# A change to a kernel

A Trainium2 kernel in raw Bass. Each change is traced through the code before it is run; then its result is given, and at the end why.

## The inputs

From the reference program:

~~~python
D_MODEL = 1024
BATCH = 1
SEQ = 512
DEPTH = 2
CHUNK = 64
Q_BLOCK = 128
MEM_LEN = 256
MLA_HEADS = 8
QK_NOPE_DIM = 64
QK_ROPE_DIM = 32
V_HEAD_DIM = 64
Q_LORA_RANK = 256
KV_LORA_RANK = 256
MLA_WIDTH = MLA_HEADS * V_HEAD_DIM
CONV_WIDTH = D_MODEL - MLA_WIDTH
CONV_TAPS = 31
IN_COLS = Q_LORA_RANK + KV_LORA_RANK + QK_ROPE_DIM + 2 * CONV_WIDTH
XA_HEADS = 4
XA_HEAD_DIM = D_MODEL // XA_HEADS
FFN_HIDDEN = ((8 * D_MODEL + 3 * 256 - 1) // (3 * 256)) * 256
ALPHA = (2.0 * DEPTH) ** 0.25
BETA = (8.0 * DEPTH) ** -0.25
ROPE_BASE = 10000.0
LN_EPS = 1e-5
RMS_EPS = 1e-6
DEPTH_2 = 1
HEAD_DIM = 64
ATTN_PAIRS = ((128, 1), (512, 4), (2048, 16))
ATTN_GROUPS = 3
ATTN_HEADS_PER_GROUP = 8
ATTN_BLOCK = 64
ROPE_THETA = 10000.0
RET_HEADS = 8
RET_QK_DIM = 64
RET_V_DIM = 128
RET_CHUNK = 128
MOE_GROUPS = 8
MOE_EXPERTS_PER_GROUP = 8
MOE_N_EXPERTS = MOE_GROUPS * MOE_EXPERTS_PER_GROUP
MOE_TOP_K = 2
MOE_HIDDEN = 512
MOE_BLOCK = 128
NORM_EPS = 1e-6
def setup_inputs(seed=0):
    out = dict(first_inputs(seed))
    for name, value in second_inputs(seed + 1).items():
        if name != "x":
            out[name + "_2"] = value
    return out
def setup_inputs(seed=0):
    import zlib
    import numpy as np
    out = dict(_drawn_inputs(seed))
    spreads = {}
    factors = {'mix_b_in': 4.368,
     'mla_q_norm': 8.0,
     'mla_kv_norm': 8.0,
     'conv_dw_b': 3.391,
     'conv_norm_g': 4.239,
     'conv_norm_b': 5.552,
     'norm_mix_w_2': 2.918,
     'b_branch_gate_2': 8.0,
     'ret_gn_w_2': 5.31,
     'norm_moe_w_2': 2.952,
     'moe_b_group_2': 6.906,
     'moe_b_expert_2': 7.187,
     'norm_final_w_2': 2.786}
    for name, (base, spread) in spreads.items():
        noise = np.random.default_rng([zlib.crc32(name.encode()), seed]).standard_normal(out[name].shape)
        drawn = base * np.exp(spread * noise) if base else spread * noise
        out[name] = jnp.asarray(drawn.astype(out[name].dtype))
    for name, factor in factors.items():
        out[name] = (out[name] * factor).astype(out[name].dtype)
    return out
~~~

## The kernel

This version passes the check below. Parts that the changes do not touch are left out, as marked.

~~~python
from contextlib import ExitStack, nullcontext
import numpy as np
import concourse.bass as bass
from concourse import mybir
F32 = mybir.dt.float32
F32R = mybir.dt.float32r
I32 = mybir.dt.int32
BF16 = mybir.dt.bfloat16
F16 = mybir.dt.float16
ALU = mybir.AluOpType
ACT = mybir.ActivationFunctionType
AX = mybir.AxisListType
P = 128
S = 512
NT = S // P
D = 1024
KD = D // P
DEPTH = 2
BANK = 512
MEM = 256
MT = MEM // P
HEADS, NOPE, ROPE, VDIM = 8, 64, 32, 64
# ... lines 23 to 37 left out
DIL = 4
# ... lines 39 to 41 left out
EXPERTS = GROUPS * PER_GROUP
EH = 512
CAP = 64
MORE = (2 * S - CAP) // CAP
BLOCKS = EXPERTS + MORE
OUTS = 3
# ... lines 48 to 56 left out
SLOT = KD * BANK // 2
WORK = 119 * 256
# ... lines 59 to 65 stand in the diff
        return self
class Lane:
    def __init__(self, net, name, engine):
        self.net, self.name, self.engine = net, name, engine
        self.seen, self.count, self.stage, self.latest, self.cursor = {}, 0, None, (None, 0), 0
    def begin(self, stage):
        self.stage, self.count = stage, 0
    def wait_ge(self, semaphore, value):
        if value and self.seen.get(semaphore, 0) < value:
            self.seen[semaphore] = value
            if self.engine is not None:
                self.engine.wait_ge(self.net.handles[semaphore], value)
    def tick(self, *mark):
        semaphore = f"{self.stage}_{self.name}_done"
        self.count += 1
        self.latest = (semaphore, self.count)
        self.net.note(mark, self.latest)
        return self.net.handles.get(semaphore), 1
    def lands(self, semaphore, *mark):
        self.net.landed[semaphore] = self.net.landed.get(semaphore, 0) + 16
        self.net.note(mark, (semaphore, self.net.landed[semaphore]))
        return self.net.handles.get(semaphore), 16
    def also(self, *mark):
        self.net.note(mark, self.latest)
    def own(self):
        return self.latest
    def matmul(self, *a, **k):
        return self.engine.matmul(*a, **k) if self.engine is not None else Nothing()
    def transpose(self, *a, **k):
        return self.engine.transpose(*a, **k) if self.engine is not None else Nothing()
    def activation(self, *a, **k):
        return self.engine.activation(*a, **k) if self.engine is not None else Nothing()
# ... lines 98 to 101 left out
    def tensor_tensor(self, *a, **k):
        return self.engine.tensor_tensor(*a, **k) if self.engine is not None else Nothing()
    def scalar_tensor_tensor(self, *a, **k):
        return self.engine.scalar_tensor_tensor(*a, **k) if self.engine is not None else Nothing()
# ... lines 106 to 113 left out
    def bn_stats(self, *a, **k):
        return self.engine.bn_stats(*a, **k) if self.engine is not None else Nothing()
    def bn_aggr(self, *a, **k):
        return self.engine.bn_aggr(*a, **k) if self.engine is not None else Nothing()
    def memset(self, *a, **k):
        return self.engine.memset(*a, **k) if self.engine is not None else Nothing()
    def dma_start(self, *a, **k):
        return self.engine.dma_start(*a, **k) if self.engine is not None else Nothing()
    def indirect_dma_start(self, *a, **k):
# ... lines 123 to 130 stand in the diff
    def take(self, e, *product):
        n, mark = self.free.pop(0)
        if mark is not None:
            e.wait_ge(*self.net.at(*mark))
        self.net.bank_of[product] = n
        return self.net.psum[n]
    def give(self, product, *mark):
        self.free.append((self.net.bank_of[product], mark))
class Net:
    def __init__(self, nc, ctx, a, result):
        self.nc, self.ctx, self.a, self.result = nc, ctx, a, result
        self.handles, self.marks, self.landed, self.bank_of = {}, {}, {}, {}
# ... lines 143 to 152 left out
    def at(self, *mark):
        return self.marks.get(mark, (None, 0)) if self.counting else self.marks[mark]
    def bank(self, *product):
        return self.psum[self.bank_of[product]] if product in self.bank_of or not self.counting else self.psum[0]
    def semaphores(self):
        for stage in STAGES:
            for lane in LANES:
                if any(v[0] == f"{stage}_{lane}_done" for v in self.marks.values()):
                    self.semaphore(f"{stage}_{lane}_done")
        for name in self.landed:
            self.semaphore(name)
    def semaphore(self, name):
# ... lines 165 to 168 left out
        at = (self.nc.sbuf_base + 31) // 32 * 32
# ... lines 170 to 173 left out
    def rounded(self, x):
        return bass.AP(self.twins[x.tensor.name], x.offset, x.ap)
    def carve_from(self, offset):
        self.taken = offset
    def carve(self, name, *free, parts=P, dt=F32, twin=False):
        n = int(np.prod(free))
        words = -(-(n if dt in (F32, I32) else (n + 1) // 2) // 8) * 8
        at = self.work_at + 4 * self.taken
        self.taken += words
        assert self.taken <= WORK, self.taken / 256
        t = self.nc.alloc_sbuf_tensor_at(name, [parts, n], dt, offset=at)
        if twin:
            self.twins[t.name] = self.nc.alloc_sbuf_tensor_at(f"{name}_rounded", [parts, n], F32R, offset=at)
        v = t[:, :]
        if len(free) == 2:
            v = v.rearrange("p (a b) -> p a b", a=free[0])
        if len(free) == 3:
            v = v.rearrange("p (a b c) -> p a b c", a=free[0], b=free[1])
        if len(free) == 4:
            v = v.rearrange("p (a b c d) -> p a b c d", a=free[0], b=free[1], c=free[2])
        return v
    def memory(self):
# ... lines 196 to 198 left out
        self.x_tok = self.sb("x_tok", [P, NT, D])
# ... lines 200 to 205 left out
        self.gain, self.shift = self.norm_room[:, 0:D], self.norm_room[:, D:2 * D]
# ... lines 207 to 221 left out
        carve, carve_from = self.carve, self.carve_from
# ... lines 223 to 342 left out
        rows_at = self.taken
# ... lines 344 to 353 left out
        self.picks = [carve(f"picks{n}", NT, EXPERTS) for n in range(2)]
# ... lines 355 to 360 left out
        self.slots_in, self.slot_rows = rooms[:, 0:CAP], rooms[:, CAP:3 * CAP].rearrange("b (h c) -> b h c", h=2)
        self.more_f, self.more_i = carve("more_f", MORE + 1), carve("more_i", MORE + 1, dt=I32)
        self.slot_f = [carve(f"slot_f{n}", NT) for n in range(2)]
        self.slot_i = [carve(f"slot_i{n}", NT, dt=I32) for n in range(2)]
        self.moe_gates = [carve(f"moe_gates{n}", NT) for n in range(2)]
        self.assign = carve("assign", 2 * NT)
        self.slot_index, self.slot_order = carve("slot_index", BLOCKS, dt=I32), carve("slot_order", CAP)
        chosen_at = self.taken
# ... lines 369 to 377 stand in the diff
        self.rows = [carve(f"rows{j}", D) for j in range(2)]
        self.xeT = [carve(f"xeT{j}", KD, 2, CAP) for j in range(2)]
        assert self.taken <= merge_tail + KD * S
        carve_from(0)
        carve_from(SLOT)
        self.mT_pair = carve("mT_pair", 2 * SLOT)
        assert self.taken <= ret_at
# ... lines 385 to 394 stand in the diff
        return self.cols[lo:hi, layer * PC_LAYER + c:layer * PC_LAYER + c + n]
    def pieces(self):
        a, plan = self.a, []
        def by_columns(label, w, c0, c1, step=2 * P, wants_split=True):
            for c in range(c0, c1, step):
                plan.append((label, w[:, c:min(c + step, c1)].rearrange("(t p) n -> p t n", p=P), wants_split))
        def by_rows(label, w, k0, k1, c0, c1, wants_split=True, step=SLOT // BANK):
# ... lines 402 to 434 left out
        for half in range(2):
# ... lines 436 to 438 left out
        for half in range(2):
# ... lines 440 to 446 left out
        for half in range(2):
            by_rows("mixer out", a["w_out_2"][0], 0, KD, half * BANK, (half + 1) * BANK)
        self.up_pieces, self.down_pieces, self.dense = {}, {}, len(plan)
        whole = lambda name, ex: (name, a[name][0, ex].rearrange("(p t) n -> p t n", p=P), False)
        for ex in range(EXPERTS):
            for name in ("moe_w1_2", "moe_w3_2"):
                label, w, _ = whole(name, ex)
# ... lines 454 to 458 left out
        self.plan = plan
        self.split_rank, self.split_piece = {}, []
        for n, (_, _, wants_split) in enumerate(plan):
# ... lines 462 to 465 left out
        self.slots = [(f"{i}", s, ()) for i, s in enumerate(self.piece_slots)]
    def add_slot(self, name, slot, *marks):
        self.slots.append((name, slot, marks))
    def piece_flat(self, n):
        _, t, width = self.plan[n][1].shape
# ... lines 471 to 475 left out
    def load_piece(self, e, n):
        name, slot, marks = self.slots[n]
        w = self.plan[n][1]
        for mark in marks:
            e.wait_ge(*self.at(*mark))
        if n == self.up_pieces[EXPERTS - 1]["moe_w3_2"][0]:
            rows = KD // 2
            to = self.expert_piece(n)
            e.dma_start(to[:, 0:rows, :], w[:, 0:rows, :]).then_inc(*e.lands("last_w3_half_landed", "last_half"))
            e.dma_start(to[:, rows:, :], w[:, rows:, :]).then_inc(*e.lands(f"piece_{name}_landed", "landed", n))
            return
        e.dma_start(self.piece_flat(n).rearrange("p (t n) -> p t n", t=w.shape[1]), w).then_inc(*e.lands(f"piece_{name}_landed", "landed", n))
    def split_high(self, e, n):
        before = self.split_rank[n] - 3
        e.wait_ge(*self.at("landed", n))
        if before >= 0:
            e.wait_ge(*self.at("used", self.split_piece[before]))
        e.activation(self.rounded(self.piece_high(n)), self.piece_flat(n), ACT.Copy).then_inc(*e.tick("high", n))
# ... lines 494 to 526 left out
    def release(self, e, n):
        e.also("used", n)
        name, slot, _ = self.slots[n]
# ... lines 530 to 543 left out
    def transposes(self, e, bank, blocks, width=P, lo=0):
        for j, block in enumerate(blocks):
            ins = e.transpose(bank[:, j * width:(j + 1) * width], block, self.ident[lo:lo + width, lo:lo + width])
        return ins
# ... lines 548 to 550 left out
        at = slice(half * S // 2, (half + 1) * S // 2)
        return lambda k: (self.xT[:, k, at], self.xT_low[:, k, at])
    def two_by_halves_pe(self, e, n, banks, key, marks):
        for half in range(2):
# ... lines 555 to 577 left out
    def rows_to_T_act(self, e, key, i, dst, parts=(0, 4)):
# ... lines 579 to 582 left out
    def rows_to_T_dve(self, e, key, i, dst, low, parts=(0, 4)):
# ... lines 584 to 589 left out
        return self.mix_params if key in ("mix0", "mix1") else (self.gain, self.shift)
    def load_norm(self, e, key, g, b, *before):
        if before:
            e.wait_ge(*self.at(*before))
        gain, shift = self.norm_params(key)
# ... lines 595 to 604 left out
    def out_tile_pe(self, e, key, kt, lhs, lhs_ready, half, k0, n, i):
        rows = self.piece_rows(n)
        last = k0 + rows == kt
        bank = self.psum[self.bank_of[key, half, i]] if k0 else self.banks.take(e, key, half, i)
# ... lines 609 to 616 left out
    def project_out_pe(self, e, key, label, kt, lhs, lhs_ready, turned=None, by_tiles=2):
        starts = list(range(0, kt, SLOT // BANK))
        for half in range(2):
# ... lines 620 to 649 left out
    def project_out_dve(self, e, key, label, kt, scale, normed, x_from, after=None, begun=0, late=0):
        pieces = 2 * len(range(0, kt, SLOT // BANK))
        first = max(pieces // 2, 3 if normed else 0)
        for _ in range(begun, first):
# ... lines 654 to 656 left out
        for _ in range(pieces - first - late):
# ... lines 658 to 664 left out
    def norm_dve(self, e, key, i):
        x = self.x_tok[:, i, :]
        gain, shift = self.norm_params(key)
# ... lines 668 to 685 left out
    def setup_act(self, e):
        a = self.a
        e.begin("setup")
        e.dma_start(self.ident[:, :], a["c_ident"]).then_inc(*e.lands("ident_load", "ident_landed"))
# ... lines 690 to 695 left out
        for name, dst, src in (("pos", self.pos_i, a["positions"][0].partition_broadcast(P)),
                               ("freq", self.freq, a["c_freq"]), ("cols", self.cols[:, :], a["cols"]),
                               ("swap_q", self.swap_q[:, :], a["c_swap_q"]), ("mask_q", self.mask_q, a["c_mask_q"])):
            e.dma_start(dst, src).then_inc(*e.lands("setup_loads", "setup_landed", name))
# ... lines 700 to 743 left out
        e.wait_ge(*e.own())
        e.tensor_scalar(self.cos_q, angle, EDGE, -EDGE, ALU.min, ALU.max).then_inc(*e.tick("cos_arg"))
# ... lines 746 to 751 stand in the diff
        return [(key, i, b) for i in range(NT) for b in (0, 4)]
    def mixer_x(self, layer):
        return "xT_in" if layer == 0 else f"xT_ffn{layer - 1}"
    def turn_pe(self, e, layer, g):
        bank = self.banks.take(e, "q_turn", layer, g)
# ... lines 757 to 764 left out
        bank = self.banks.take(e, "q_swap", layer, g)
# ... lines 766 to 770 left out
        bank = self.banks.take(e, "q", layer, h // 2)
# ... lines 772 to 774 left out
        bank = self.banks.take(e, "k", layer, h // 2)
# ... lines 776 to 780 left out
    def turn_act(self, e, layer, g):
        e.wait_ge(*self.at("pe", "q_turn", layer, g))
        e.wait_ge(*(self.at("q_rotated", layer, 4 * g - 1) if g else self.at("kr_rotated", layer)))
        e.activation(self.turn_raw, self.bank("q_turn", layer, g)[:, :], ACT.Copy).then_inc(*e.tick("raw", layer, g))
# ... lines 785 to 789 left out
    def head_act(self, e, layer, h):
# ... lines 791 to 793 left out
        e.activation(self.heads_q[h % 2][0:NOPE, :], self.bank("q", layer, h // 2)[rows, :], ACT.Copy).then_inc(
            *e.tick("q_copied", layer, h))
        e.wait_ge(*self.at("pe", "k", layer, h // 2))
        e.activation(self.heads_k[h % 2][0:NOPE, :], self.bank("k", layer, h // 2)[rows, :], ACT.Copy).then_inc(
# ... lines 798 to 818 left out
    def mixer_pe(self, e, layer):
        e.begin(f"mixer{layer}")
        l, banks, at = layer, self.banks, self.at
        x_key = self.mixer_x(l)
        n = self.pe_piece(e, "latents")
        for i in range(NT):
# ... lines 825 to 827 left out
            self.product(e, bank[:, :], self.x_tile(i), self.piece_cols(n, 0, BANK), KD // 2, last=False).then_inc(
# ... lines 829 to 835 left out
        for i in range(NT):
            e.wait_ge(*self.piece_ready(n))
            self.product(e, self.bank("c", l, i)[:, :], lambda k: self.x_tile(i)(KD // 2 + k),
                         self.piece_cols(n, 0, BANK), KD // 2, first=False).then_inc(*e.tick("pe", "c", l, i, 1))
# ... lines 840 to 859 left out
        bank = banks.take(e, "kr_swap", l)
# ... lines 861 to 889 left out
        for n in range(len(steps) + 3):
# ... lines 891 to 927 left out
            if 3 <= n:
# ... lines 929 to 932 left out
                bank, row = self.bank("y", l, h // 2), (h % 2) * VDIM
# ... lines 934 to 942 left out
        bank = self.banks.take(e, "zT", layer, i)
# ... lines 944 to 1005 left out
        l, at = layer, self.at
# ... lines 1007 to 1092 left out
        l, at = layer, self.at
# ... lines 1094 to 1173 left out
        bank = self.bank("zT", layer, i)
# ... lines 1175 to 1185 left out
        for _ in range(most):
# ... lines 1187 to 1214 left out
        l, banks, at = layer, self.banks, self.at
# ... lines 1216 to 1286 left out
        for _ in range(begun, 2 * len(range(0, kt, SLOT // BANK))):
# ... lines 1288 to 1290 left out
        l, at, a = layer, self.at, self.a
# ... lines 1292 to 1337 left out
        l, at = layer, self.at
# ... lines 1339 to 1394 left out
        for key in (f"mix{layer}", f"cross{layer}"):
# ... lines 1396 to 1399 left out
        l, banks = layer, self.banks
# ... lines 1401 to 1431 left out
        banks = [self.banks.take(e, "a_qk", 0, n) for n in range(2)]
        e.wait_ge(*self.piece_ready(piece))
        for half in range(2):
# ... lines 1435 to 1473 left out
        l, at, a = layer, self.at, self.a
# ... lines 1475 to 1504 left out
        l, at = layer, self.at
# ... lines 1506 to 1548 left out
    def square_act(self, e, i, out_row, key, *ready):
        for mark in ready:
            e.wait_ge(*self.at(*mark))
        e.activation(out_row, self.x_tok[:, i, :], ACT.Square, accum_out=self.small[:, 40 + i:41 + i]).then_inc(
            *e.tick(key, "squared", i))
    def rms_dve(self, e, i, out_row, gain, key, loaded, apart=1):
        self.rms_arg_dve(e, i, key)
        self.rms_row_dve(e, i, out_row, gain, key, loaded, apart)
    def rms_arg_dve(self, e, i, key):
        e.wait_ge(*self.at(key, "squared", i))
        self.root_dve(e, i, 1, self.small[:, 40 + i:41 + i], 1.0 / D, RMS_EPS, key, i)
    def rms_row_dve(self, e, i, out_row, gain, key, loaded, apart=1):
        e.wait_ge(*self.at("root", key, i))
        e.wait_ge(*self.at(*loaded))
        x = self.x_tok[:, i, :]
        if apart > 1:
            out_row = out_row.rearrange("p (t a) -> p t a", t=apart)
            x, gain = (v.rearrange("p (a t) -> p t a", t=apart) for v in (x, gain))
        e.scalar_tensor_tensor(out=out_row, in0=x, scalar=self.root[:, i, 0:1], in1=gain,
                               op0=ALU.mult, op1=ALU.mult).then_inc(*e.tick(key, "rms", i))
# ... lines 1569 to 1573 left out
    def rotate_dve(self, e, pair, n):
        buf = (self.qs, self.ks)[n // NG][pair % 2][:, n % NG, :]
        bank = self.bank("a_qk", pair, n)
# ... lines 1577 to 1579 left out
        for b in range(4):
            to, other = self.swapped(b)
# ... lines 1582 to 1609 left out
        bank, x = self.banks.take(e, "a_v", pair, n), self.x_tile(n)
# ... lines 1611 to 1656 left out
    def items_beside(self, n):
# ... lines 1658 to 1661 left out
        items = [(pair, item) for item in self.pair_items()[lo:hi]]
        return items[:1], items[1:-1], items[-1:]
    def attention_pe(self, e):
# ... lines 1665 to 1668 left out
        for n in range(len(steps) + 1):
# ... lines 1670 to 1674 left out
            last = len(steps) - DIL
# ... lines 1676 to 1713 left out
        bank = self.banks.take(e, "apT", n, 2)
# ... lines 1715 to 1719 left out
        bank = self.banks.take(e, "ay", pair) if r == 0 else self.bank("ay", pair)
# ... lines 1721 to 1734 left out
    def attention_act(self, e):
        e.begin("attention")
        a, at = self.a, self.at
# ... lines 1738 to 1744 left out
        for n in range(len(steps) + 1):
            first, second, others = self.items_beside(n)
            last = len(steps) - DIL
# ... lines 1748 to 1773 left out
        at = 4 * ((2 * n + hh) % 4)
# ... lines 1775 to 1833 left out
    def tokens_by_pe(self, e, label, done):
        for half in range(2):
            for i in range(NT):
                self.banks.take(e, label, half, i)
            for k0 in (0, KD // 2):
                n = self.pe_piece(e, label)
                for i in range(NT):
                    e.wait_ge(*self.piece_ready(n))
                    self.product(e, self.bank(label, half, i)[:, :], lambda k: self.x_tile(i)(k0 + k),
                                 self.piece_cols(n, 0, BANK), KD // 2, first=(k0 == 0), last=(k0 > 0)).then_inc(
# ... lines 1844 to 1849 left out
        bank = self.banks.take(e, "rs", h, j)
# ... lines 1851 to 1858 left out
        banks, at = self.banks, self.at
# ... lines 1860 to 1895 left out
    def retention_act(self, e):
        e.begin("retention")
        a, at = self.a, self.at
        e.wait_ge(*at("pe", "ay", DIL * (AH // 2) - 1))
        for name, dst, src in (("ahead", self.ahead, a["c_ahead"]), ("behind", self.behind, a["c_behind"]),
                               ("cos", self.cos_r, a["c_cos_a"]),
# ... lines 1902 to 1907 stand in the diff
        e.activation(y_, y_, ACT.Exp).then_inc(*e.tick("lg_exp"))
        e.wait_ge(*at("lg_plus"))
        e.activation(l_, u_, ACT.Ln).then_inc(*e.tick("lg_log"))
        for half in range(2):
# ... lines 1912 to 1930 left out
        for half in range(2):
            self.act_piece(e, "retention v")
            self.act_piece(e, "retention v")
            for i in range(NT):
                e.wait_ge(*at("pe", "retention v", half, i, KD // 2))
                e.activation(self.v_r[half][:, i, :], self.bank("retention v", half, i)[:, :],
                             ACT.Copy).then_inc(*e.tick("r_v", half, i))
            if half == 0:
                self.decay_exp_act(e, 4)
        for h in range(RH):
# ... lines 1941 to 1943 left out
            for i in range(NT):
                dst = self.y_ret[:, i, h * RV:(h + 1) * RV]
                e.wait_ge(*at("r_centered", h, i))
                e.activation(dst, dst, ACT.Copy, scale=self.root[:, h % 4, i:i + 1]).then_inc(*e.tick("r_out", h, i))
# ... lines 1948 to 1961 left out
        own = self.table(h)[:, (NT - 1) * P:NT * P]
# ... lines 1963 to 1965 left out
        at = (NT - 1 - j) * P
# ... lines 1967 to 1972 left out
    def retention_dve(self, e):
        e.begin("retention")
        at = self.at
# ... lines 1976 to 1997 left out
        for half in range(2):
            self.dve_piece(e, "retention gate")
            self.dve_piece(e, "retention gate")
            for i in range(NT):
                dst = self.y_ret[:, i, half * BANK:(half + 1) * BANK]
                e.wait_ge(*at("r_gate", half, i))
                e.wait_ge(*at("ret_norm", "gain"))
                e.tensor_tensor(dst, dst, self.gain[:, half * BANK:(half + 1) * BANK], ALU.mult).then_inc(
# ... lines 2006 to 2011 left out
        for label, buf in (("retention q", self.q_r), ("retention k", self.k_r)):
            for c4 in range(4):
# ... lines 2014 to 2017 left out
                for b in range(4):
                    to, other = self.swapped(b)
# ... lines 2020 to 2027 left out
        for half in range(2):
# ... lines 2029 to 2086 left out
        banks, at = self.banks, self.at
        y_of = {"attention": (lambda k: (self.y_attT[:, k, :], self.y_attT_low[k]), NT, [("ay_split", pair) for pair in range(4)]),
                "retention": (lambda k: (self.y_retT[:, k, :], self.y_retT_low[:, k, :]), KD, self.x_marks("y_retT"))}
        for c0, branch in self.merge_groups():
# ... lines 2091 to 2122 left out
        at = self.at
        for c0, branch in self.merge_groups():
# ... lines 2125 to 2145 left out
        at = self.at
        for c0, branch in self.merge_groups():
# ... lines 2148 to 2174 left out
        banks, at = self.banks, self.at
        W = GROUPS + EXPERTS
        bank = banks.take(e, "router")
# ... lines 2178 to 2189 left out
        bank = banks.take(e, "rank")
# ... lines 2191 to 2201 left out
        bank = self.banks.take(e, key)
        for _ in range(count):
# ... lines 2204 to 2207 left out
        bank = self.banks.take(e, "count")
# ... lines 2209 to 2222 left out
        a, at = self.a, self.at
# ... lines 2224 to 2270 left out
    def row(self, x, n):
# ... lines 2272 to 2274 left out
        at = self.at
# ... lines 2276 to 2285 left out
        e.tensor_tensor(logits, self.bank("router")[:, 0:NT * W].rearrange("p (i w) -> p i w", i=NT),
                        self.row(self.router_b, W), ALU.add).then_inc(*e.tick("logits"))
# ... lines 2288 to 2327 left out
        at = self.at
# ... lines 2329 to 2351 left out
        e.tensor_copy(self.more_i, self.more_f).then_inc(*e.tick("more"))
    def gates_dve(self, e):
        at = self.at
# ... lines 2355 to 2367 left out
    def picked_dve(self, e, out, n, by):
        e.wait_ge(*e.own())
        e.tensor_tensor(self.wide, self.picks[n], by, ALU.mult).then_inc(*e.tick())
        e.wait_ge(*e.own())
        e.tensor_reduce(out, self.wide, AX.X, ALU.add).then_inc(*e.tick())
    def picks_dve(self, e, n):
        pick = self.picks[n]
        e.wait_ge(*e.own())
        e.tensor_tensor(pick.rearrange("p i (g e) -> p i g e", g=GROUPS),
                        self.oh_g.unsqueeze(3).broadcast_to([P, NT, GROUPS, PER_GROUP]),
                        self.ohs[n].unsqueeze(2).broadcast_to([P, NT, GROUPS, PER_GROUP]), ALU.mult).then_inc(*e.tick())
        self.picked_dve(e, self.v4[7 + 2 * n], n, self.rank)
        self.picked_dve(e, self.v4[8 + 2 * n], n, self.row(self.iota64, EXPERTS))
    def slots_dve(self, e, n):
# ... lines 2382 to 2384 left out
        e.tensor_scalar(fl, rk, float(CAP), None, ALU.is_ge).then_inc(*e.tick())
# ... lines 2386 to 2396 left out
        e.tensor_copy(self.slot_i[n], self.slot_f[n]).then_inc(*e.tick("slots", n))
    def gather_pe(self, e, q):
        ch = self.chosen[q % 2]
        for half in range(2):
            bank = self.banks.take(e, "rows", q, half)
            e.wait_ge(*self.at("chosen", q))
# ... lines 2403 to 2412 left out
        for half in range(2):
# ... lines 2414 to 2420 left out
        for half in range(2):
# ... lines 2422 to 2424 left out
        bank, x = self.bank("hidden", n), self.xeT[n // 2 % 2]
# ... lines 2426 to 2433 left out
    def hidden_T_pe(self, e, n):
        bank = self.banks.take(e, "ehidT", n)
        e.wait_ge(*self.at("hidden", n))
        self.transposes(e, bank, [self.hids[n % 2][:, j * P:(j + 1) * P] for j in range(EH // P)], CAP, CAP).then_inc(
# ... lines 2438 to 2440 left out
        bank, hT = self.banks.take(e, "out", n), self.ehidT[n % 2]
# ... lines 2442 to 2454 left out
    def experts_pe(self, e):
        e.begin("experts")
        last = range(self.dense - 3, self.dense)
# ... lines 2458 to 2478 left out
        for n in range(3, EXPERTS - 1):
# ... lines 2480 to 2482 left out
            if n % 2 == 0:
# ... lines 2484 to 2498 stand in the diff
        self.banks.take(e, "hidden", ex)
        for half in range(2):
# ... lines 2501 to 2510 left out
        bank = self.banks.take(e, "slot_index")
# ... lines 2512 to 2527 left out
    def rows_act(self, e, q):
        for half in range(2):
            e.wait_ge(*self.at("pe", "rows", q, half))
            e.activation(self.rows[q % 2][:, half * BANK:(half + 1) * BANK], self.bank("rows", q, half)[:, :],
                         ACT.Copy).then_inc(*e.tick("rows", q, half))
    def silu_act(self, e, n):
# ... lines 2534 to 2536 left out
        e.activation(self.silus[n % 2], self.bank("hidden", n)[0:CAP, :], ACT.Silu).then_inc(*e.tick("e_silu", n))
    def hidden_T_act(self, e, n):
        e.wait_ge(*self.at("pe", "ehidT", n))
        e.activation(self.ehidT[n % 2].rearrange("p a b -> p (a b)"), self.bank("ehidT", n)[:, 0:4 * CAP],
# ... lines 2541 to 2554 stand in the diff
    def experts_pool(self, e):
        e.begin("experts")
        e.wait_ge(*self.at("no_rows"))
        e.wait_ge(*self.at("router_tables", "iota"))
        for n in range(2):
            e.wait_ge(*self.at("slots", n))
            for i in range(NT):
                at = n * NT + i
                e.indirect_dma_start(out=self.slot_table[:, :], in_=self.assign[:, at:at + 1], in_offset=None,
                                     out_offset=bass.IndirectOffsetOnAxis(ap=self.slot_i[n][:, i:i + 1], axis=0)).then_inc(
                    *e.lands(f"assigned{at}", "assigned", at))
        for at in range(2 * NT):
            e.wait_ge(*self.at("assigned", at))
# ... lines 2568 to 2574 stand in the diff
        e.activation(self.g8, self.g8, ACT.Exp).then_inc(*e.tick("g8_exp"))
        e.wait_ge(*self.at("apart"))
        e.activation(self.v4[5], self.v4[5], ACT.Exp).then_inc(*e.tick("apart_exp"))
    def experts_act(self, e):
        e.begin("experts")
# ... lines 2580 to 2582 left out
        self.silu_act(e, 1)
        self.out_act(e, 0)
# ... lines 2585 to 2590 stand in the diff
            self.silu_act(e, n - 1)
            self.out_act(e, n - 2)
# ... lines 2593 to 2604 stand in the diff
            e.tensor_copy(self.xeT[q % 2][:, 4 * half:4 * half + 4, :, :].rearrange("p a b c -> p (a b c)"),
                          self.bank("xeT", q, half)[:, :]).then_inc(*e.tick("xeT", q, half))
# ... lines 2607 to 2617 left out
        for half in range(2):
# ... lines 2619 to 2622 left out
    def experts_dve(self, e):
        e.begin("experts")
        for n in range(EXPERTS + 1):
# ... lines 2626 to 2642 left out
                self.slots_dve(e, 1)
            if n == 4:
# ... lines 2645 to 2650 stand in the diff
        for j in range(MORE):
            n = EXPERTS + j
# ... lines 2653 to 2676 left out
    def chosen_dve(self, e, q, local):
        for i in range(NT):
            e.tensor_tensor(self.rounded(self.chosen[q % 2][:, i, :, :]),
                            self.from_far.unsqueeze(1).broadcast_to([P, 2, CAP]),
                            local[:, i, :].unsqueeze(2).broadcast_to([P, 2, CAP]),
                            ALU.is_equal).then_inc(*(e.tick("chosen", q) if i == NT - 1 else e.tick()))
    def more_chosen_dve(self, e, first):
        q = first // 2
        e.wait_ge(*self.at("pe", "rows", q - 2, 1))
        for n in (first, first + 1):
            base = float(n * CAP)
            for i in range(NT):
# ... lines 2689 to 2695 left out
                e.tensor_tensor(self.rounded(ch), self.rounded(ch).bitcast(F32), tmp, ALU.add).then_inc(
# ... lines 2697 to 2701 left out
    def more_sp(self, e):
        for j in range(MORE):
            for n, (view, name) in enumerate(zip(self.more_views, ("moe_w1_2", "moe_w3_2", "moe_w2_2"))):
                w = self.a[name][0]
                if j == 0:
                    for _, _, marks in self.three:
                        e.wait_ge(*self.at(*marks[0]))
                else:
                    e.wait_ge(*self.at("pe", "out", EXPERTS + j - 1))
                ex = e.value_load(self.more_i[0:1, j:j + 1], min_val=0, max_val=EXPERTS - 1)
# ... lines 2712 to 2753 stand in the diff
        self.setup_pe(e)
        for layer in range(DEPTH):
# ... lines 2756 to 2758 left out
        self.attention_pe(e)
        self.retention_pe(e)
# ... lines 2761 to 2769 stand in the diff
            self.mixer_act(e, layer)
            self.cross_act(e, layer)
# ... lines 2772 to 2792 left out
    def gpsimd(self, e):
# ... lines 2794 to 2800 left out
        self.router_pool(e)
        self.experts_pool(e)
# ... lines 2803 to 2808 stand in the diff
            e.dma_start(self.x_tok[:, i, :], self.a["x"][0, i * P:(i + 1) * P, :]).then_inc(
                *e.lands(f"x{i}_load", "x_landed", i))
            if n is not None:
# ... lines 2812 to 2828 stand in the diff
    def count(self):
        self.run([Lane(self, name, None) for name in ("tensor", "scalar", "vector", "gpsimd", "sync")])
# ... lines 2831 to 2836 left out
def both_blocks(nc, a, result):
    with ExitStack() as ctx:
# ... lines 2839 to 2842 left out
        def _(e):
            net.tensor(Lane(net, "tensor", e))
        @block.scalar
        def _(e):
            net.scalar(Lane(net, "scalar", e))
        @block.vector
        def _(e):
            net.vector(Lane(net, "vector", e))
        @block.gpsimd
        def _(e):
            net.gpsimd(Lane(net, "gpsimd", e))
        @block.sync
        def _(e):
# ... lines 2856 to 2860 left out
        for lo, half in blocks:
# ... lines 2862 to 2876 left out
    (w0, _), (w1, d1), (w2, d2) = WINDOWS
# ... lines 2878 to 2948 left out
~~~

## The check

Each version is built for the chip and then run in the instruction-level simulator with its race detector on. The run must end, and the outputs must be finite and agree with the reference within bounds. A version can fail by a data race, a semaphore race, a deadlock, NaN or inf, wrong values, a read of memory that it has not written, or a refusal by the build. The simulator fills memory that was never written with NaN and refuses most reads of bytes that still belong to an earlier tile.

## Change 1, to the kernel above

~~~diff
--- before.py
+++ after.py
@@ -59,7 +59,7 @@
 SCRATCH = 4096
 XT_LOW_AT = 84 * 256
 STAGES = ("setup", "mixer0", "cross0", "ffn0", "mixer1", "cross1", "ffn1", "attention", "retention", "merge",
-          "router", "experts", "more", "combine")
+          "router", "experts", "more", "combine", "last")
 LANES = ("tensor", "scalar", "vector", "gpsimd")
 class Nothing:
     def then_inc(self, semaphore, by):
@@ -123,8 +123,10 @@
         return self.engine.indirect_dma_start(*a, **k) if self.engine is not None else Nothing()
     def value_load(self, ap, **k):
         return self.engine.value_load(ap, **k) if self.engine is not None else 0
-    def branch(self, flag):
-        return self.engine.If(self.engine.value_load(flag) > 0) if self.engine is not None else nullcontext()
+    def read_flag(self, flag):
+        self.flag = self.engine.value_load(flag) if self.engine is not None else 0
+    def branch(self):
+        return self.engine.If(self.flag > 0) if self.engine is not None else nullcontext()
 class Banks:
     def __init__(self, net):
         self.net, self.free = net, [(n, None) for n in range(8)]
@@ -369,9 +371,13 @@
         self.chosen = [carve(f"chosen{j}", NT, 2, CAP, twin=True) for j in range(2)]
         gated = [carve(f"gate_and_hidden{j}", EH) for j in range(2)]
         self.silus, self.hids = [g[0:CAP, :] for g in gated], [g[CAP:2 * CAP, :] for g in gated]
+        self.last_gate = [carve(f"last_gate{n}", NT, 2) for n in range(2)]
+        self.last_sel, self.last_selT = carve("last_sel", NT, 2, CAP), carve("last_selT", NT, P)
         assert self.taken <= WORK - 2 * SLOT
         carve_from(0)
         self.outs = [carve(f"outs{j}", BANK) for j in range(OUTS)]
+        self.last_rows = [self.outs[(EXPERTS - 2) % OUTS], self.outs[(EXPERTS - 1) % OUTS]]
+        self.more_out = self.outs[(EXPERTS - 3) % OUTS]
         self.ehidT = [carve(f"ehidT{j}", EH // P, CAP) for j in range(2)]
         assert self.taken <= SLOT
         carve_from(rows_at)
@@ -385,10 +391,11 @@
         carve_from(WORK - 2 * SLOT)
         self.tail_pair = carve("tail_pair", 2 * SLOT)
         carve_from(ret_at)
-        self.fetched = {(i, n): carve(f"fetched{i}_{n}", D) for i in range(NT) for n in range(2)}
         self.results = [carve(f"results{i}", D) for i in range(NT)]
-        carve_from(chosen_at)
         self.last_gain = carve("last_gain", D)
+        assert self.taken <= rows_at
+        carve_from(107 * 256)
+        self.zeros = carve("zeros", BANK)
         self.y_rows = nc.dram_tensor("y_rows", [2 * 2 * S, BANK], F32, kind="Internal").ap()
         self.slot_table = nc.dram_tensor("slot_table", [BLOCKS * CAP, 1], F32, kind="Internal").ap()
     def col(self, layer, c, n=1, lo=0, hi=P):
@@ -746,6 +753,7 @@
     def setup_pool(self, e):
         e.begin("setup")
         e.memset(self.power[:, :], -0.5).then_inc(*e.tick("power"))
+        e.memset(self.zeros, 0.0).then_inc(*e.tick("zeros"))
     def work_free(self, layer):
         return (f"ffn{layer - 1}b", "summed", 1, NT - 1)
     def x_marks(self, key):
@@ -1902,6 +1910,10 @@
                                ("sin", self.sin_r, a["c_sin_a"]),
                                ("decays", self.root[:, 0:2, :], a["decays"].partition_broadcast(P))):
             e.dma_start(dst, src).then_inc(*e.lands("side_loads", "r_tables", name))
+        e.wait_ge(*at("zeros"))
+        e.dma_start(self.y_rows.rearrange("(p r) d -> p r d", p=P),
+                    self.zeros.unsqueeze(1).broadcast_to([P, 2 * 2 * S // P, BANK])).then_inc(
+            *e.lands("rows_cleared", "rows_cleared"))
         self.load_norm(e, "ret_norm", a["ret_gn_w_2"][0], None, "ffn1b", "normed", NT - 1)
         y_, u_, l_ = (self.log_scratch[:, j * 16:(j + 1) * 16] for j in range(3))
         e.wait_ge(*at("lg_min"))
@@ -2484,15 +2496,34 @@
                 self.rows_T_pe(e, n // 2)
             if n == 5:
                 self.slot_index_pe(e)
+                self.more_flag(e)
             self.lower_pe(e, n - 2)
             self.hidden_T_pe(e, n - 1)
         last = EXPERTS - 1
         self.lower_pe(e, last - 2)
+        self.last_sel_pe(e)
         self.upper_pe(e, last - 1)
         self.last_upper_pe(e, last)
         self.lower_pe(e, last - 1)
         self.hidden_T_pe(e, last)
         self.lower_pe(e, last)
+    def last_sel_pe(self, e):
+        bank = self.banks.take(e, "last_selT")
+        e.wait_ge(*self.at("last_sel"))
+        self.transposes(e, bank, [self.last_sel[:, i, :, :].rearrange("p a c -> p (a c)") for i in range(NT)]).then_inc(
+            *e.tick("pe", "last_selT"))
+        self.banks.give(("last_selT",), "last_selT")
+    def last_rows_pe(self, e):
+        e.begin("last")
+        e.wait_ge(*self.at("last_selT"))
+        for i in range(NT):
+            for half in range(2):
+                bank = self.banks.take(e, "last_add", i, half)
+                for n in (EXPERTS - 2, EXPERTS - 1):
+                    e.wait_ge(*(self.at("out", n) if half else self.at("out_half", n)))
+                e.matmul(bank[:, :], self.last_selT[:, i, :], self.last_rows[half], start=True, stop=True).then_inc(
+                    *e.tick("pe", "last_add", i, half))
+                self.banks.give(("last_add", i, half), "last_added", i, half)
     def last_upper_pe(self, e, ex):
         (gate,), (up,) = self.up_pieces[ex]["moe_w1_2"], self.up_pieces[ex]["moe_w3_2"]
         wg, wu = self.upper([gate]), self.upper([up])
@@ -2541,14 +2572,25 @@
                      ACT.Copy).then_inc(*e.tick("ehidT", n))
     def out_act(self, e, n):
         e.wait_ge(*self.at("pe", "out", n))
-        if n >= OUTS:
+        if n >= EXPERTS:
+            e.wait_ge(*self.at("stored", EXPERTS - 3 if n == EXPERTS else n - 1))
+        elif n >= OUTS:
             e.wait_ge(*self.at("stored", n - OUTS))
-        e.activation(self.outs[n % OUTS], self.bank("out", n)[:, :], ACT.Copy).then_inc(*e.tick("out", n))
+        to = self.more_out if n >= EXPERTS else self.outs[n % OUTS]
+        e.activation(to, self.bank("out", n)[:, :], ACT.Copy).then_inc(*e.tick("out", n))
+    def last_out_act(self, e, n):
+        a = n - (EXPERTS - 2)
+        e.wait_ge(*self.at("pe", "out", n))
+        e.wait_ge(*self.at("stored", EXPERTS - 4))
+        for half in range(2):
+            e.activation(self.last_rows[half][a * CAP:(a + 1) * CAP, :], self.bank("out", n)[half * CAP:(half + 1) * CAP, :],
+                         ACT.Copy).then_inc(*(e.tick("out", n) if half else e.tick("out_half", n)))
     def out_pool(self, e, n, semaphore):
         e.wait_ge(*self.at("out", n))
         if n:
-            e.wait_ge(*self.at("stored", n - 1))
-        e.indirect_dma_start(out=self.y_rows[:, :], in_=self.outs[n % OUTS], in_offset=None,
+            e.wait_ge(*self.at("stored", EXPERTS - 3 if n == EXPERTS else n - 1))
+        source = self.more_out if n >= EXPERTS else self.outs[n % OUTS]
+        e.indirect_dma_start(out=self.y_rows[:, :], in_=source, in_offset=None,
                              out_offset=bass.IndirectOffsetOnAxis(ap=self.slot_index[:, n:n + 1], axis=0),
                              bounds_check=2 * 2 * S - 1, oob_is_err=False).then_inc(
             *e.lands(f"{semaphore}{n % OUTS}", "stored", n))
@@ -2568,7 +2610,9 @@
         e.dma_start(self.slots_in, self.slot_table.rearrange("(b c) o -> b (c o)", c=CAP)).then_inc(
             *e.lands("slot_table_load", "slot_table"))
         e.wait_ge(*self.at("slot_index"))
-        for n in range(EXPERTS):
+        e.wait_ge(*self.at("rows_cleared"))
+        self.more_flag(e)
+        for n in range(EXPERTS - 2):
             self.out_pool(e, n, "rows_sent")
     def gates_act(self, e):
         e.wait_ge(*self.at("g8"))
@@ -2585,6 +2629,7 @@
         self.rows_act(e, 1)
         self.hidden_T_act(e, 1)
         self.gates_act(e)
+        self.more_flag(e)
         for n in range(3, EXPERTS - 1):
             if n % 2 == 0:
                 self.rows_act(e, n // 2)
@@ -2593,12 +2638,15 @@
             self.hidden_T_act(e, n - 1)
         last = EXPERTS - 1
         self.out_act(e, last - 2)
+        e.wait_ge(*self.at("pe", "last_selT"))
+        e.activation(self.last_selT.rearrange("p i t -> p (i t)"), self.bank("last_selT")[:, :], ACT.Copy).then_inc(
+            *e.tick("last_selT"))
         self.silu_act(e, last - 1)
         self.hidden_T_act(e, last - 1)
         self.silu_act(e, last)
         self.hidden_T_act(e, last)
-        self.out_act(e, last - 1)
-        self.out_act(e, last)
+        self.last_out_act(e, last - 1)
+        self.last_out_act(e, last)
     def rows_T_dve(self, e, q):
         for half in range(2):
             e.wait_ge(*self.at("pe", "xeT", q, half))
@@ -2645,6 +2693,23 @@
                 self.slot_index_dve(e)
             if n == 5:
                 self.gates_dve(e)
+                self.more_flag(e)
+            if n == EXPERTS - 2:
+                self.last_sel_dve(e)
+    def last_sel_dve(self, e):
+        at = EXPERTS - 2
+        for n in range(2):
+            e.wait_ge(*e.own())
+            e.tensor_tensor(self.last_gate[n], self.picks[n][:, :, at:at + 2],
+                            self.moe_gates[n].unsqueeze(2).broadcast_to([P, NT, 2]), ALU.mult).then_inc(*e.tick())
+        e.wait_ge(*e.own())
+        e.tensor_tensor(self.last_gate[0], self.last_gate[0], self.last_gate[1], ALU.add).then_inc(*e.tick())
+        e.wait_ge(*e.own())
+        e.wait_ge(*self.at("chosen", at // 2))
+        for i in range(NT):
+            e.tensor_tensor(self.last_sel[:, i, :, :], self.rounded(self.chosen[at // 2 % 2][:, i, :, :]).bitcast(F32),
+                            self.last_gate[0][:, i, :].unsqueeze(2).broadcast_to([P, 2, CAP]), ALU.mult).then_inc(
+                *(e.tick("last_sel") if i == NT - 1 else e.tick()))
     def more_pe(self, e):
         e.begin("more")
         views = self.more_views
@@ -2712,42 +2777,63 @@
                 src = w[bass.ds(ex, 1), :, :].rearrange("o (p t) n -> p (o t) n", p=P)
                 e.dma_start(view, src).then_inc(
                     *e.lands("more_landed", "more_landed", j, n))
+        for i, n in self.fetched:
+            e.wait_ge(*self.at("fetched", i, n))
+        e.wait_ge(*self.at("stored", EXPERTS + MORE - 1))
+        self.fetch(e, "refetched")
+    def more_flag(self, e):
+        e.wait_ge(*self.at("more"))
+        e.read_flag(self.more_i[0:1, MORE:MORE + 1])
     def further(self, e, body):
-        e.wait_ge(*self.at("more"))
-        before, latest = dict(e.seen), e.latest
-        with e.branch(self.more_i[0:1, MORE:MORE + 1]):
+        before, latest, free = dict(e.seen), e.latest, list(self.banks.free)
+        with e.branch():
             body(e)
             e.wait_ge(*self.at("pe", "out", EXPERTS + MORE - 1))
             e.wait_ge(*self.at("out", EXPERTS + MORE - 1))
             e.wait_ge(*self.at("hidden", EXPERTS + MORE - 1))
             e.wait_ge(*self.at("stored", EXPERTS + MORE - 1))
             e.wait_ge(*self.at("more_landed", MORE - 1, 2))
-        e.seen, e.latest = before, latest
+            for i, n in self.fetched:
+                e.wait_ge(*self.at("refetched", i, n))
+        e.seen, e.latest, self.banks.free = before, latest, free
     def combine_act(self, e):
         e.begin("combine")
         e.wait_ge(*self.at("pe", "rows", EXPERTS // 2 - 1, 1))
         e.dma_start(self.last_gain, self.a["norm_final_w_2"].partition_broadcast(P)).then_inc(
             *e.lands("last_norm_load", "last_norm", "gain"))
         for i in range(NT):
-            self.square_act(e, i, self.results[i], "last_norm", ("combined", i, 1), ("stored", EXPERTS - 1))
+            self.square_act(e, i, self.results[i], "last_norm", ("last_added", i, 1))
     def combine_pool(self, e):
         e.begin("combine")
         for i in range(NT):
             self.root_pool(e, i, 1, "last_norm", i)
+    def fetched_dve(self, e, i):
+        x = self.x_tok[:, i, :]
+        for n in range(2):
+            e.wait_ge(*self.at("fetched", i, n))
+            e.wait_ge(*e.own())
+            e.scalar_tensor_tensor(out=x, in0=self.fetched[i, n], scalar=self.moe_gates[n][:, i:i + 1], in1=x,
+                                   op0=ALU.mult, op1=ALU.add).then_inc(*e.tick("combined", i, n))
+    def last_added_dve(self, e, i):
+        e.wait_ge(*self.at("combined", i, 1))
+        for half in range(2):
+            x = self.x_tok[:, i, half * BANK:(half + 1) * BANK]
+            e.wait_ge(*self.at("pe", "last_add", i, half))
+            e.tensor_tensor(x, x, self.bank("last_add", i, half)[:, :], ALU.add).then_inc(*e.tick("last_added", i, half))
+    def last_row_dve(self, e, i):
+        self.rms_row_dve(e, i, self.results[i], self.last_gain, "last_norm", ("last_norm", "gain"))
     def combine_dve(self, e):
         e.begin("combine")
-        for i in range(NT + 1):
-            for n in range(2):
-                if i < NT:
-                    x = self.x_tok[:, i, :]
-                    e.wait_ge(*self.at("fetched", i, n))
-                    e.wait_ge(*e.own())
-                    e.scalar_tensor_tensor(out=x, in0=self.fetched[i, n], scalar=self.moe_gates[n][:, i:i + 1], in1=x,
-                                           op0=ALU.mult, op1=ALU.add).then_inc(*e.tick("combined", i, n))
-                if i and n == 0:
-                    self.rms_arg_dve(e, i - 1, "last_norm")
+        self.fetched_dve(e, 0)
+        self.fetched_dve(e, 1)
+        for i in range(NT):
+            self.last_added_dve(e, i)
+            if i + 2 < NT:
+                self.fetched_dve(e, i + 2)
             if i:
-                self.rms_row_dve(e, i - 1, self.results[i - 1], self.last_gain, "last_norm", ("last_norm", "gain"))
+                self.last_row_dve(e, i - 1)
+            self.rms_arg_dve(e, i, "last_norm")
+        self.last_row_dve(e, NT - 1)
     def tensor(self, e):
         self.clear_slots()
         self.banks = Banks(self)
@@ -2761,9 +2847,13 @@
         self.merge_pe(e)
         self.router_pe(e)
         self.experts_pe(e)
-        self.three = self.slots[len(self.plan):len(self.plan) + 3]
+        self.fetch_slots = self.slots[len(self.plan):len(self.plan) + 2]
+        self.fetched = {(i, n): self.fetch_slots[i // 2][1][:, (i % 2 * 2 + n) * D:(i % 2 * 2 + n + 1) * D]
+                        for i in range(NT) for n in range(2)}
+        self.three = self.slots[len(self.plan) + 2:len(self.plan) + 5]
         self.more_views = [s.rearrange("p (t n) -> p t n", n=n) for (_, s, _), n in zip(self.three, (EH, EH, D))]
         self.further(e, self.more_pe)
+        self.last_rows_pe(e)
     def scalar(self, e):
         self.setup_act(e)
         for layer in range(DEPTH):
@@ -2803,6 +2893,11 @@
         self.further(e, self.more_pool)
         self.combine_pool(e)
         e.wait_ge(*self.at("written", NT - 1))
+    def fetch(self, e, key):
+        for (i, n), f in self.fetched.items():
+            row = 2 * (n * S + i * P)
+            e.dma_start(f, self.y_rows[row:row + 2 * P, :].rearrange("(p h) d -> p (h d)", h=2)).then_inc(
+                *e.lands(f"rows_{key}{i}_{n}", key, i, n))
     def sync(self, e):
         last_up = max(n for n, (label, _, _) in enumerate(self.plan) if label == "ffn up")
         for i, n in ((0, 0), (1, None), (2, 1), (3, None)):
@@ -2812,17 +2907,19 @@
                 self.load_piece(e, n)
         for n in range(2, len(self.plan)):
             self.load_piece(e, n)
+            if n == self.down_pieces[15]:
+                self.more_flag(e)
             if n == last_up:
                 for mark in self.x_marks("xT_cross1"):
                     e.wait_ge(*self.at(*mark))
                 e.dma_start(self.mix_gain, self.a["norm_mix_w_2"][0].partition_broadcast(P)).then_inc(
                     *e.lands("mix_gain_load", "mix_gain_landed"))
+        for _, _, marks in self.fetch_slots:
+            for mark in marks:
+                e.wait_ge(*self.at(*mark))
+        e.wait_ge(*self.at("stored", EXPERTS - 3))
+        self.fetch(e, "fetched")
         self.further(e, self.more_sp)
-        e.wait_ge(*self.at("stored", EXPERTS - 1))
-        for (i, n), f in self.fetched.items():
-            row = 2 * (n * S + i * P)
-            e.dma_start(f, self.y_rows[row:row + 2 * P, :].rearrange("(p h) d -> p (h d)", h=2)).then_inc(
-                *e.lands(f"rows_fetched{i}_{n}", "fetched", i, n))
         for i in range(NT):
             e.wait_ge(*self.at("last_norm", "rms", i))
             e.dma_start(self.result[0, i * P:(i + 1) * P, :], self.results[i]).then_inc(*e.lands("stores", "written", i))
~~~

### Trace

1. The hunks in order.
 - `STAGES` gains "last".
 - `branch` is split into `read_flag` and `branch`.
 - New carves: `last_gate`, `last_sel`, `last_selT`, aliases `last_rows` and `more_out`; `fetched` moves into two weight slots; `last_gain` moves; `zeros` is carved at 107*256.
 - Setup pool memsets `zeros`; `retention_act` DMAs it over all of `y_rows`.
 - PE gets `last_sel_pe` and `last_rows_pe`; ACT gets `last_out_act` and the `last_selT` copy.
 - `out_act`/`out_pool` use `more_out` for n >= 64; pool stores only n < 62.
 - DVE gets `last_sel_dve`; `further` restores the bank list; SP fetches before the branch and again inside it; combine is reordered.

2. Constants. EXPERTS = 64 (`MOE_N_EXPERTS`), MORE = (1024-64)//64 = 15, BLOCKS = 79. OUTS = 3, so 62%3 = 2, 63%3 = 0, 61%3 = 1. `last_rows` = [outs[2], outs[0]], `more_out` = outs[1]. Block 61 lies in outs[1], 60 in outs[0], 59 in outs[2].

3. Does `last_out_act` overwrite an outs buffer still being stored? It writes outs[2] and outs[0] after `stored, 60`. `out_pool` for 60 waits for `stored, 59`, so both old tenants have left. Block 61 keeps outs[1] until `stored, 61`, and `out_act(64)` waits for `stored, EXPERTS - 3` = 61. Closed by those two waits.

4. Which rows does `last_rows` hold? For n = 62, a = 0: `last_rows[half][0:64]` takes bank rows half*64..half*64+64. For 63, a = 1, partitions 64:128. `last_selT` columns come from `last_sel[:, i]` flattened "p (a c)", a = expert and c = slot: partition a*64+c. Contraction agrees. `y_rows` has BANK-wide rows, two per token, and the out bank has two 64-row halves, which agrees with half h in rows h*64. The ACT copies from partitions 64:128 to 0:64 use quadrant starts.

5. Shapes of matmul: lhsT `last_selT[:, i, :]` [128,128], rhs `last_rows[half]` [128,512], out one bank of 512 fp32. All plain F32 tiles. `last_sel` is [P, NT, 2, CAP], `last_selT` [P, NT, P], the bank copy 512 columns. `transposes` uses width P and four blocks: 512 columns. Fine.

6. Does `last_sel_dve` read the right `chosen`? at//2 = 31, 31%2 = 1. It runs at n == 62 of the DVE loop after whatever writes `chosen` for q=31; the explicit `chosen, 31` wait is on a mark, and a wait before its producer on the same engine would hang. The lines that call `chosen_dve` in the loop are left out. `xeT` for q=31 must be ready for expert 62, and PE gathers q = n//2 at n even; so `chosen` 31 comes by n about 60 to 62. In `experts_act`, `rows_act(e, n // 2)` at n = 62 puts q = 31 at n = 62 on ACT, with n in range(3, 63). DVE must have chosen it at or before its n = 62 iteration. The new block is printed at the end of the iteration body, after the omitted lines; this is consistent.

7. Is `chosen` 31 overwritten later? `more_chosen_dve` reuses it for q = 32 (buffer 0) and 33 (buffer 1), on the same DVE queue later, after `pe rows q-2`. `last_sel` is its own buffer. DVE read before DVE write, in a FIFO engine, and many ticked waits lie between. No overlap.

8. Selection multiplies by gate: `picks[n][:, :, 62:64]` times `moe_gates[n]`. Is `picks` still intact and are gates computed? `gates_dve` is at n == 5. Does `chosen` carry tokens beyond CAP? Its local ranks are compared with slots 0..63, so overflowing ranks match nothing. An overflowing pick goes to a `more` block through `y_rows`. A token whose pick is 62 or 63 in range never lands in `y_rows`, whose zeros give a zero addend. Sums agree.

9. Who writes `y_rows` first? The zero DMA in `retention_act`, and pool waits on `rows_cleared`. Extent 2048 rows = 128*16; source broadcast step 0 in the middle dim, free 512. Shapes [128,16,512] match. Issued from ACT with its own semaphore.

10. Do `zeros` stay intact from setup until retention? It is carved at 107*256 words, two 256-word units, to 109*256. WORK = 119*256; SLOT = 8*512/2 = 2048 words = 8 units. WORK-2*SLOT = 103 units, so `zeros` lies in `tail_pair`'s range 103..119. Who uses `tail_pair`? Its uses are among left-out lines, as are the earlier carves in mixers, cross and ffn. XT_LOW_AT is 84 units; an `xT_low` of KD*S = 4096 words bf16/F32 would span 84..100 as F32. Whether 107..109 stays unused cannot be seen. The later user of that region, `tail_pair` as weight slots during experts, would need to come after the zero DMA: its slot marks are in left-out `add_slot` calls, and the diff alters none. The DMA is issued at retention start behind `pe ay` of the last pair; router and merge come between. `tail_pair` presumably is handed out after router/merge. The race detector would want an ordering after the zero DMA; for `rows_cleared` only pool waits, in `experts_pool`, after `slot_index`. Question: does some write over `zeros` happen with no path from `rows_cleared`? `slot_index` is made at experts n = 4..5, while loads into `tail_pair` may begin earlier on marks from merge or router. But a FIFO detail: the `load_norm` issued behind it on ACT has its own semaphore, and DMA completion is not FIFO. Whether the unseen slot mark carries that ordering is open.

11. Carve extents continue: `last_gate` 2*8 words, `last_sel` 512, `last_selT` 512, total 1040 words over the previous end, asserted `<= WORK - 2*SLOT`; the true total cannot be formed. The freed `fetched` (8*1024 words) makes room for `last_gain`, asserted `<= rows_at`: results 4*1024 + 1024 = 5120 against 8192+4096 formerly. Does `last_gain` overwrite live data? It waits for `pe rows 31 1`, printed unchanged, and sits above `results` at ret_at+4096, former `fetched` territory, where formerly writes waited for `stored 63`. `mT_pair` ends at or below ret_at; `fetched` in the earlier version was written after all experts. Whether expert weight slots live there is left out, though `results` in the same region is written only after `last_added`.

12. The weight slots for `fetched`: `fetch_slots` are the first two slots past the plan, `three` the next three. Each slot is 2*... four 1024-word rows = 4096 words = KD*BANK, one whole expert slot. The SP waits their marks before fetching, then `stored 61`. Slots after the plan are those released last, and five of them are needed; releases of expert pieces 62 and 63 supply four of the five. SP waits for `stored 61` before the branch; nothing on the PE, ACT or pool side depends on `fetched`. No cycle.

13. Refetch in the branch: it waits `fetched` all (SP), `stored 78`, then rewrites `fetched` buffers. DVE, inside its own branch, waits for `refetched`, so it reads after. If the branch is not taken, `further` restores `seen`, and `combine` waits `fetched`. If taken, `combine` waits also pass. DVE does not read between. Semaphores are separate names; `rows_refetched{i}_{n}` only counted when taken.

14. Reads of the flag: PE, ACT, DVE read after `more` ticks. DVE's `more_flag` at n == 5 follows its producer. On PE at n==5, `slot_index_pe` precedes; `more` is earlier or needs only earlier PE work. SP reads it after `down_pieces[15]`, whose slots free once early experts have run. The pool reads before stores. `self.flag` is a value_load register per engine; `more_sp` loads further registers only inside the branch. The waits for a flag register held across the experts loop are plain.

15. Banks: `further` restores `banks.free`, so `last_rows_pe` takes banks by pre-branch marks. With the branch taken, banks used by `more` must be drained: the branch ends with waits on `out 78` and `hidden 78`, but is every evacuation covered? `rows`, `xeT`, `ehidT` are consumed before `out 78` in dependency order. Waits pre-branch: marks at `out 63`, `ehidT 63` and so on. In `last_rows_pe`, eight takes; the 8 give/take cycles need `last_added`, which DVE makes after `fetched`. `give(..)` of product keys holds. `self.net.bank_of` is net-wide, keyed uniquely.

16. Is `last_selT` ordered? PE waits `last_sel`, ACT copies after `pe last_selT`, PE waits `last_selT`. PE's place is before `upper_pe(62)`; DVE needs `chosen 31` plus hidden of 61 or so. DVE at n == 62 may, within its omitted body, wait on PE's `upper` of n-1 = 61, already issued. ACT copies before `silu_act(62)`. No cycle is seen.

17. `combine`: `square_act` reads `x_tok` after `last_added i 1` and writes `results[i]`; dropped `stored 63` is replaced, since `last_added` implies `fetched`, which follows `stored 61`. `last_added_dve` waits `combined, i, 1`, own tick; for i = 0 that precedes. `rms_arg_dve` for i comes after its squares.

18. Weighing: the riskiest access is the `zeros` store at 107..109 units, whose intermediate users are left out; next the unseen `chosen` order. The printed waits for `last_rows`, `more_out`, `y_rows` and the refetch all close, `stored 60`, `stored 61` and `rows_cleared` being the closing lines. The forecast is a pass, with a race over `zeros` the main alternative.

Verdict before the run: it passes the check (chance of passing: 66 in 100).

### Result

The version passed the check. It also gave the right result on a Trainium2 chip.

## Why change 1 passed

A near version deadlocked:

~~~text
DeadlockException: Deadlock detected!
simulate(): machine quiescent with 15 timeline(s) still parked — deadlock:
  The program has branches, so an instruction said to be still to come may never run.
  Core 0: PE is stuck at I-14426 (EventSemaphore, just before kernel.py:93): more_scalar_done (Sem147) is 0 and must be >= 56. ACT I-17060 (Activation, kernel.py:97) would have added 1, but ACT has gone past it and it hasn't run.
  Core 0: SP is stuck at I-24039 (DMACopy, kernel.py:121): combine_vector_done (Sem150) is 4 and must be >= 14. DVE I-21862 (TensorTensor, kernel.py:103) would add 1, but DVE is stuck at it; 19 more instructions would add to it.
[cut]
~~~

From that version to this one:

~~~diff
--- before.py
+++ after.py
@@ -60,5 +60,5 @@
 XT_LOW_AT = 84 * 256
 STAGES = ("setup", "mixer0", "cross0", "ffn0", "mixer1", "cross1", "ffn1", "attention", "retention", "merge",
-          "router", "experts", "more", "combine")
+          "router", "experts", "more", "combine", "last")
 LANES = ("tensor", "scalar", "vector", "gpsimd")
 class Nothing:
@@ -2515,4 +2515,5 @@
         self.banks.give(("last_selT",), "last_selT")
     def last_rows_pe(self, e):
+        e.begin("last")
         e.wait_ge(*self.at("last_selT"))
         for i in range(NT):
@@ -2785,5 +2786,5 @@
         e.read_flag(self.more_i[0:1, MORE:MORE + 1])
     def further(self, e, body):
-        before, latest = dict(e.seen), e.latest
+        before, latest, free = dict(e.seen), e.latest, list(self.banks.free)
         with e.branch():
             body(e)
@@ -2795,5 +2796,5 @@
             for i, n in self.fetched:
                 e.wait_ge(*self.at("refetched", i, n))
-        e.seen, e.latest = before, latest
+        e.seen, e.latest, self.banks.free = before, latest, free
     def combine_act(self, e):
         e.begin("combine")
~~~

The easiest break is work on PE placed after a branch that may be skipped. `Lane` and `Banks` count marks at build time, as if the branch ran. So nothing after `further` may wait for a mark that only the branch body increments.

Two lines keep this. `e.seen, e.latest, self.banks.free = before, latest, free` restores the bank list, so each `take` in `last_rows_pe` draws on the list as it stood before the branch. `e.begin("last")` starts a fresh count, so the `last_add` marks name `last_tensor_done`, not a `more` count that includes skipped ticks.

The near version lacked both. Its message says PE needs `more_scalar_done` >= 56 while it is 0, and that ACT "has gone past it and it hasn't run": a bank taken after the branch carried a mark given inside it. DVE stood at its TensorTensor with `combine_vector_done` at 4, the four ticks of `fetched_dve` for 0 and 1. That fits the first `last_added_dve` waiting for PE, and SP waited behind it.

The message shows the bank fault. The count fault that `begin` prevents follows from `tick` in the code; alone it was not run. The rule comes from the code and the message.

The trace in hindsight. The forecast was right. Step 15 decided it: "takes banks by pre-branch marks". It never tested the semaphore count, so `e.begin("last")` went unexamined, and step 18 left the branch out of its closing lines.

Step 12 is false: "nothing on the PE, ACT or pool side depends on `fetched`". ACT's `square_act` waits for `last_added`, which follows `combined`, which waits for `fetched`. No cycle results. Step 4's "two per token" holds only per pick: `y_rows` has `2 * 2 * S` rows, four per token. Its conclusion is unchanged.

In step 15, "the 8 give/take cycles need `last_added`" is a guess: with eight banks free, eight takes need none, and most gives are left out.

Steps 6, 10 and 16 rested on left-out lines. For the inputs run, the result settles the doubts over `zeros` and the order of `chosen`. A taken branch is not shown.

To carry over. When work is added after a conditional block in a kernel that counts marks at build time, check that each bank mark and semaphore count used afterwards can be reached with the block skipped.
